# Transformer layer: modulated attention, gated convolution branch and feed-forward network

A Trainium2 kernel in Tile, and a series of changes to it. Each change is traced through the code, then its result is given.

The kernel builds a list of `units`, each with a load, an optional weight split and a piece of work, and emits them in one loop that issues loads and splits ahead of the work. Projection weights and activations are split into a high and a low F32R part, and PE adds three products per tile in PSUM. The head loads and normalizes `x` and `ctx`, computes the first two modulation vectors in eight groups, and interleaves key and value matmuls as queued `pieces`; the later units do the gates, attention, convolution, output projection and feed-forward part. Tiles come from tagged pools with fixed slot counts, such as four `mm`, two `aux` and one two-bank `big` tile in PSUM. PE and SP always follow program order, DVE does so in the head, the middle and two short late spans, and the framework's dependency tracking inserts the waits between engines and DMAs.

## The inputs

The reference program's inputs, by name, type and shape:

~~~text
x: float32 [1, 256, 2048]
c: float32 [1, 2048]
ctx: float32 [1, 256, 2048]
c_ctx: float32 [2048]
w_mod: float32 [1, 2048, 12288]
b_mod: float32 [1, 12288]
w_in: float32 [1, 2048, 11264]
attn_sink: float32 [1, 16]
conv_w: float32 [1, 31, 2048]
conv_b: float32 [1, 2048]
conv_norm_g: float32 [1, 2048]
conv_norm_b: float32 [1, 2048]
w_attn_proj: float32 [1, 2048, 2048]
w_conv_proj: float32 [1, 2048, 2048]
w_out: float32 [1, 2048, 2048]
ln1_g: float32 [1, 2048]
ln1_b: float32 [1, 2048]
w_ffn_in: float32 [1, 2048, 11264]
w_ffn_out: float32 [1, 5632, 2048]
ln2_g: float32 [1, 2048]
ln2_b: float32 [1, 2048]
~~~

## The kernel

This version passes the check below. Parts that the changes do not touch are left out, as marked.

~~~python
from contextlib import ExitStack
import numpy as np
import concourse.bass as bass
import concourse.tile as tile
from concourse import mybir
from concourse._compat import with_exitstack
F32 = mybir.dt.float32
F32R = mybir.dt.float32r
AF = mybir.ActivationFunctionType
OP = mybir.AluOpType
AX = mybir.AxisListType
ET = mybir.EngineType
PSUM = bass.MemoryType.PSUM
P = 128
SEQ = 256
D = 2048
KT = D // P
H = 16
HKV = 4
G = H // HKV
DH = 128
NK = 512
FF = 5632
NF = FF // P
TAPS = 31
PAD = TAPS // 2
GRID_W = 64
ALPHA = 2.0 ** 0.25
EPS = 1e-6
NEG = -1e30
SCALE = DH ** -0.5
OFF_K = H * DH
OFF_V = OFF_K + HKV * DH
OFF_A = OFF_V + HKV * DH
OFF_GT = OFF_A + D
OFF_GA = OFF_GT + D
OFF_GC = OFF_GA + D
LOADS = 4
HEAD_LOADS = 5
HEAD_SPLIT = 3
HEAD_MAN = 1
PIECES = {0: (3, 2, 2, 1, 0), 1: (1, 1, 2, 1, 1), 7: (3, 2, 2, 0, 0)}
V3 = (4, 0)
V4 = (4, 2)
RAWS = 3
TCKW = {}
SPLITS = 2
URGENT = 2000
BUDGET = (3.1, 2.9, 3.1, 3.1)
ROWS = (60, 35, 0, 45, 50, 70, 60, 25)
LN1_DVE = ((0, 2), ())
LN1_FROM = -1
LN1_TO = 1
LN1_MANUAL = {ET.PE, ET.SP, ET.DVE}
MANUAL = {ET.PE, ET.SP, ET.DVE}
MEMSET = 1
START_GAP = 1
ACT_TAPS = ()
Z_GAP = 4
LAST = 0
ROW_HALF = 1
EXTRA = 0.9
LATE = 5
FO_MAN = -1
LAST_COLS = ((0, 512), (512, 256), (768, 256))
OUT_COLS = (((0, 1024), (1024, 1024)), ((0, 512), (512, 512), (1024, 512), (1536, 256), (1792, 256)))
PE_ROWS = {"g1": 8}
ROW_GAP = 2
# ... lines 69 to 92 left out
def layer(ctx, tc, x, c, cx, c_ctx, w_mod, b_mod, w_in, attn_sink, conv_w, conv_b, conv_norm_g, conv_norm_b,
# ... lines 94 to 96 left out
    cp = ctx.enter_context(tc.tile_pool(name="cp", bufs=1))
    sb = ctx.enter_context(tc.tile_pool(name="sb", bufs=1))
    pp = ctx.enter_context(tc.tile_pool(name="pp", bufs=1, space=PSUM))
    ctx.enter_context(tc.manual_schedule(engines={ET.PE, ET.SP}))
    def t16(shape, name, dt=F32):
        return sb.tile(shape, dt, name=name, tag="t16", bufs=7)
    def t8(shape, name, dt=F32):
        return sb.tile(shape, dt, name=name, tag="t8", bufs=2)
    def sg(name, shape=(P, 512), dt=F32):
        return sb.tile(list(shape), dt, name=name, tag="sg", bufs=6)
    def small(n, name):
        return sb.tile([P, n], F32, name=name, tag="small" + name, bufs=2)
    def mm(name):
        return pp.tile([P, 512], F32, name=name, tag="mm", bufs=4)
    def aux(name):
        return pp.tile([P, 512], F32, name=name, tag="aux", bufs=2)
    def big(name):
        return pp.tile([P, 2, 512], F32, name=name, tag="big", bufs=1)
    flip = [0, True]
    def copy(o, i):
        flip[0] ^= 1
        if flip[0] or not flip[1]:
            act.activation(o, i, AF.Copy)
        else:
            dve.tensor_copy(o, i)
    def hi_lo(hi, lo, src):
        act.activation(hi, src, AF.Copy)
        dve.tensor_sub(lo, src, hi.bitcast(F32))
    cst = cp.tile([P, 1028], F32, name="cst")
    ident = cst[:, 0:128]
    ones = cst[:, 896:1024]
    sel = cst[:, 1024:1026]
    eps = cst[:, 1026:1027]
    rope_c = cst[:, 128:384].rearrange("p (t d) -> p t d", t=2)
    rope_s = cst[:, 384:640].rearrange("p (t d) -> p t d", t=2)
    masks = cst[:, 640:896].rearrange("p (t d) -> p t d", t=2)
    v1 = cp.tile([P, P], F32, name="v1")
    rows = lambda a: a.rearrange("o (k f) -> (o k) f", f=P)
    cc = cp.tile([32, P], F32, name="cc")
    sp.dma_start(cc[0:16], rows(c))
    sp.dma_start(cc[16:32], rows(c_ctx))
    sp.dma_start(cst[:, 0:128], consts[:, 0:128])
    act.dma_start(cst[:, 128:1028], consts[:, 128:1028])
    nsink = cp.tile([P, H], F32, name="nsink")
    sink = cp.tile([P, H], F32, name="sink")
    act.dma_start(v1[0:32], rows(b_mod[:, 0:2 * D]))
    vT = cp.tile([P, 112], F32, name="vT")
    cwT = cp.tile([P, 496], F32, name="cwT")
    csil = cp.tile([P, KT, 32], F32, name="csil")
    ones_d = cp.tile([P, P], F32, name="ones_d")
    shv = cp.tile([P, KT, 2], F32, name="shv")
    scv = cp.tile([P, KT, 2], F32, name="scv")
    mvx = cp.tile([P, 2, 2], F32, name="mvx")
    rsx = cp.tile([P, 2], F32, name="rsx")
    mvc = cp.tile([P, 2, 2], F32, name="mvc")
    rsc = cp.tile([P, 2], F32, name="rsc")
    mod2 = cp.tile([P, 2, KT], F32, name="mod2")
    AB = cp.tile([P, 2, KT], F32, name="AB")
    conv_bT, cn_gT, cn_bT, ln1_gT, ln1_bT = (vT[:, 32 + 16 * i:48 + 16 * i] for i in range(5))
    def rstd(r, var, tmp):
        dve.tensor_scalar(tmp[0], var, EPS, None, op0=OP.add)
        act.activation(tmp[1], tmp[0], AF.Sqrt)
        dve.reciprocal(r, tmp[1])
        dve.tensor_tensor(tmp[1], r, r, OP.mult)
        dve.scalar_tensor_tensor(tmp[1], tmp[0], -0.5, tmp[1], OP.mult, OP.mult)
        dve.scalar_tensor_tensor(r, tmp[1], 1.5, r, OP.add, OP.mult)
    def row_stats(xt, mv, r, name):
        st = sb.tile([P, 2, 4, 6], F32, name="st" + name, tag="st", bufs=2)
        for t in range(2):
            for q in range(4):
                dve.bn_stats(st[:, t, q, :], xt[:, t, 512 * q:512 * (q + 1)])
            dve.bn_aggr(mv[:, t, :], st[:, t])
        tm = small(4, "rs")
        rstd(r, mv[:, :, 1], (tm[:, 0:2], tm[:, 2:4]))
    units = []
    now = [0, False]
    later = {}
    def defer(f, cost, half=0, d=1):
        if now[1]:
            later.setdefault((now[0] + d, half), []).append((f, cost))
        else:
            f()
    def run_later(half):
        t = 0
        for f, cost in later.pop((now[0], half), ()):
            f()
            t += cost
        return t
    class Unit:
        pass
    def unit(kind, src, work, post=None, shape=(P, 4, 512)):
        u = Unit()
        u.kind, u.src, u.work, u.post, u.shape = kind, src, work, post, list(shape)
        u.after, u.fill, u.extra, u.keep = [], None, 0.0, False
        units.append(u)
        return u
    def wsrc(w, k0, c0, nk=4, ncol=512):
        return w[k0 * P:(k0 + nk) * P, c0:c0 + ncol].rearrange("(k p) n -> p k n", p=P)
    def emit_load(u, i):
# ... lines 196 to 200 left out
        for n in range(2):
            raw = sb.tile([P, h, u.shape[2]], F32, name=f"raw{i}{n}", tag="raw", bufs=2 * RAWS)
            sp.dma_start(raw, u.src[:, h * n:h * n + h])
            u.raw.append(raw)
    def emit_split(u, i, half, later=False):
        nk, nc_ = u.shape[1:]
        h = max(1, nk // 2)
        a = h * half
        if half == 0:
            u.hi, u.lo = [], []
            if u.keep:
                u.both = t16([P, 2, nk, nc_], f"hl{i}", F32R)
        if u.keep:
            hi, lo = u.both[:, 0, a:a + h], u.both[:, 1, a:a + h]
        else:
            hi = sb.tile([P, h, nc_], F32R, name=f"hi{i}_{a}", tag="whi", bufs=2 * SPLITS)
            lo = sb.tile([P, h, nc_], F32R, name=f"lo{i}_{a}", tag="wlo", bufs=2 * SPLITS)
        u.hi += [hi[:, k] for k in range(h)]
        u.lo += [lo[:, k] for k in range(h)]
        src = u.raw[half]
        with tc.high_priority(offset=URGENT):
            act.activation(hi, src, AF.Copy)
            if later:
                return lambda: dve.tensor_sub(lo, src, hi.bitcast(F32))
            dve.tensor_sub(lo, src, hi.bitcast(F32))
# ... lines 226 to 238 left out
    def mm_ws(ps, xh, xl, k0, u, first, last):
        for ct, ki in [(ct, ki) for a in (0, 2) for ct in range(4) for ki in (a, a + 1)]:
            cs = slice(P * ct, P * ct + P)
            o = ps[ct // 2][:, 256 * (ct % 2):256 * (ct % 2) + 256]
            if True:
                k = k0 + ki
                l = last and ki == 3
                pe.matmul(o, u.hi[ki][:, cs], xh[:, k, :], start=first and ki == 0 and ct % 2 == 0, stop=False,
                          skip_group_check=True)
                pe.matmul(o, u.hi[ki][:, cs], xl[:, k, :], start=False, stop=False, skip_group_check=True)
                pe.matmul(o, u.lo[ki][:, cs], xh[:, k, :], start=False, stop=l, skip_group_check=True)
    def chunk(lst, mul, w, c0, x2, post, name, rate=0, late=False):
        st = {}
        held = []
        for q in range(4):
            def work(u, q=q):
                if q == 0:
                    st["ps"] = [mm(f"{name}{i}") for i in range(2)]
                if not late:
                    mul(st["ps"], x2[0], x2[1], 4 * q, u, q == 0, q == 3)
                    return
                held.append(u)
                mul([st["ps"][0]], x2[0], x2[1], 4 * q, u, q == 0, q == 3, (0,))
                if q == 3:
                    post(st["ps"], 0)
                    for n, i in enumerate((2, 3, 0, 1)):
                        mul([st["ps"][1]], x2[0], x2[1], 4 * i, held[i], n == 0, n == 3, (1,))
                        if n == 1:
                            env["low"] = split_next()
                            ln1_rest(0, range(4))
                            env["low"] += split_next()
                    post(st["ps"], 1)
            u = unit("w", wsrc(w, 4 * q, c0), work, (lambda: post(st["ps"])) if q == 3 and not late else None)
            u.keep = late and q < 2
            lst.append(u)
            add_rows(rate)
    class Lazy:
        def __init__(self):
            self.v = [None, None]
        def __getitem__(self, i):
            return self.v[i]
    hT, hcT, aT, yT, mT, h2T = (Lazy() for _ in range(6))
    env = {}
    def load_x(src, name):
        xt = t16([P, 2, D], name)
        for t in range(2):
            sp.dma_start(xt[:, t, :], src[P * t:P * t + P, :])
        env[name] = xt
    def norm_x(name, mv, r):
        xt = env[name]
        row_stats(xt, mv, r, name)
        for t in range(2):
            dve.tensor_scalar(xt[:, t, :], xt[:, t, :], mv[:, t, 0:1], r[:, t:t + 1], op0=OP.subtract, op1=OP.mult)
        xT = t16([P, KT, SEQ], name + "T")
        for k2 in range(KT // 2):
            ps = mm(f"{name}t{k2}").rearrange("p (k s) -> p k s", k=2)
            for i in range(2):
                for t in range(2):
                    k = 2 * k2 + i
                    pe.transpose(ps[:, i, P * t:P * t + P], xt[:, t, P * k:P * k + P], ident)
            act.activation(xT[:, 2 * k2:2 * k2 + 2, :], ps, AF.Copy)
        env[name + "T"] = xT
    def vectors():
        ps = aux("cps")
        pe.transpose(ps[:, 0:32], cc, ident[0:32, 0:32])
        dve.memset(csil, 0.0)
        act.activation(csil[:, :, 0:2], ps[:, 0:32].rearrange("p (s k) -> p k s", s=2), AF.Silu)
    def vectors2():
        ps = mm("vps")
        pe.transpose(ps[:, 0:32], v1[0:32], ident[0:32, 0:32])
        dve.tensor_copy(vT[:, 0:32], ps[:, 0:32])
    def load_vectors():
        v2 = env["v2"] = sb.tile([P, 4, P], F32, name="v2", tag="sg", bufs=6)
        cw_rows = conv_w.rearrange("t (k f) -> (t k) f", f=P)
        for i, a in enumerate((conv_b, conv_norm_g, conv_norm_b, ln1_g, ln1_b)):
            act.dma_start(v1[16 * i:16 * i + 16], rows(a))
        act.dma_start(v2[:, 0:3, :], cw_rows[0:384].rearrange("(i p) f -> p i f", p=P))
        act.dma_start(v2[0:112, 3, :], cw_rows[384:496])
        act.dma_start(sink, bass.AP(tensor=attn_sink.tensor, offset=attn_sink.offset, ap=[[0, P], [1, H]]))
    def vectors3():
        ps = aux("vps3")
        pe.transpose(ps[:, 0:80], v1[0:80], ident[0:80, 0:80])
        dve.tensor_copy(vT[:, 32:112], ps[:, 0:80])
    def vectors4():
        v2 = env["v2"]
        ps = aux("vps2")
        for i in range(4):
            n = 128 if i < 3 else 112
            pe.transpose(ps[:, P * i:P * i + n], v2[0:n, i, :], ident[0:n, 0:n])
        dve.tensor_copy(cwT, ps[:, 0:496])
        dve.tensor_scalar(nsink, sink, -1.0, None, op0=OP.mult)
        dve.tensor_scalar(ones_d, ones, 1.0 / D, None, op0=OP.mult)
    def mod_head(k0, kind):
        st = {}
        c0 = (0, D)[kind] + P * k0
        def load(q):
            if f"wm{kind}" not in env:
                env[f"wm{kind}"] = t16([P, KT, 2 * P], f"wm{kind}")
            st["w"] = env[f"wm{kind}"]
            sp.dma_start(st["w"][:, 8 * q:8 * q + 8, :], wsrc(w_mod, 8 * q, c0, 8, 2 * P))
        def evac():
            st["a"] = sg(f"moda{k0}{kind}", (P, 2 * P))
            act.activation(st["a"], st["ps"][:, 0:2 * P], AF.Copy)
        def reduce():
            ps = aux(f"modr{k0}{kind}")
            for i in range(2):
                pe.matmul(ps[:, 2 * i:2 * i + 2], st["a"][:, P * i:P * i + P], sel, start=i == 0, stop=i == 1,
                          skip_group_check=True)
            ks = slice(k0, k0 + 2)
            bm = vT[:, 16 * kind + k0:16 * kind + k0 + 2].unsqueeze(2).to_broadcast([P, 2, 2])
            r = ps[:, 0:4].rearrange("p (k s) -> p k s", s=2)
            if kind == 0:
                dve.tensor_tensor(shv[:, ks, :], r, bm, OP.add)
            else:
                dve.scalar_tensor_tensor(scv[:, ks, :], r, 1.0, bm, OP.add, OP.add)
        us = []
        for q in range(2):
            def work(u, q=q):
                if q == 0:
                    st["ps"] = aux(f"mod{k0}{kind}")
                for i in range(8):
                    j = i % 4
                    pe.matmul(st["ps"][32 * j:32 * j + 32, 0:2 * P], csil[:, 8 * q + i, :], st["w"][:, 8 * q + i, :],
                              start=q == 0 and i < 4, stop=q == 1 and i >= 4, skip_group_check=True,
                              tile_position=(0, 32 * j))
            us.append(unit("f", lambda q=q: load(q), work, evac if q == 1 else None))
        return us, reduce
    def modulate(k0):
        if k0 == 0:
            hT.v = [t16([P, KT, SEQ], f"hhi", F32R), t16([P, KT, SEQ], f"hlo", F32R)]
        ks = slice(k0, k0 + 2)
        for s, src in ((1, "ctx"), (0, "x")):
            if s == 0:
                hi, lo = hT[0][:, ks, :], hT[1][:, ks, :]
            else:
                if k0 == 0:
                    env["hc"] = t8([P, 2, 2, 2, SEQ], "hc", F32R)
                hi, lo = (env["hc"][:, k0 // 2 % 2, i] for i in range(2))
            xT = env[src + "T"]
            tmp = sg(f"hm{s}{k0}", (P, 2, SEQ))
            for i in range(2):
                k = k0 + i
                dve.tensor_scalar(tmp[:, i, :], xT[:, k, :], scv[:, k, s:s + 1], shv[:, k, s:s + 1],
                                  op0=OP.mult, op1=OP.add)
            hi_lo(hi, lo, tmp)
    def rope(dst, ps, t):
# ... lines 385 to 387 left out
        dve.tensor_tensor(dv, v, cb, OP.mult)
        t2 = sg("rope")
        pv = ps.rearrange("p (h a f e) -> p h a f e", h=G, a=2, f=2)
        tv = t2.rearrange("p (h a f e) -> p h a f e", h=G, a=2, f=2)
# ... lines 392 to 395 left out
        dve.tensor_add(dst, dst, t2)
    pieces = []
    def run_pieces(n):
        for _ in range(min(n, len(pieces))):
            pieces.pop(0)()
    def kv_piece(u, k0, i, kind, s):
        k = k0 + i
        if s == 0:
            if k == 0:
                env[f"kv{kind}"] = [mm(f"kv{kind}{t}") for t in range(2)]
            ps, f, l = env[f"kv{kind}"], k == 0, k == KT - 1
            hi, lo = hT[0][:, k, :], hT[1][:, k, :]
        else:
            if i == 0:
                b = env["kvb"] = big(f"kvc{k0}{kind}")
            b = env["kvb"]
            ps, f, l = [b[:, 0, :], b[:, 1, :]], i == 0, i == 1
            hi, lo = (env["hc"][:, k0 // 2 % 2, z, i, :] for z in range(2))
        cs = slice(512 * kind, 512 * kind + 512)
        for t in range(2):
            ts = slice(P * t, P * t + P)
            pe.matmul(ps[t], hi[:, ts], u.hi[i][:, cs], start=f, stop=False, skip_group_check=True)
            pe.matmul(ps[t], hi[:, ts], u.lo[i][:, cs], start=False, stop=False, skip_group_check=True)
            pe.matmul(ps[t], lo[:, ts], u.hi[i][:, cs], start=False, stop=l, skip_group_check=True)
        if s == 1 and i == 1:
            if "kx" not in env:
                env["kx"] = t8([P, 2, 2, 512], "kx")
                kv = t16([P, 4096], "kvt")
                env["kT"] = kv[:, 0:2048].rearrange("p (h k) -> p h k", h=HKV)
                env["v"] = kv[:, 2048:4096].rearrange("p (k f) -> p k f", k=4)
            dst = env["kx"][:, 1] if kind == 0 else env["v"][:, 2:4, :]
            if k0 == 0:
                copy(dst, b)
            else:
                dve.tensor_add(dst, b, dst)
    def kv_unit(k0):
        order = ((0, 1), (0, 0), (1, 1), (1, 0))
        def work(u):
            for kind, s in order:
                for i in range(2):
                    pieces.append(lambda kind=kind, s=s, i=i: kv_piece(u, k0, i, kind, s))
        return unit("w", wsrc(w_in, k0, OFF_K, 2, 1024), work, shape=(P, 2, 1024))
    def kv_rope():
        kr = env["kr"] = env["kx"][:, 0]
        env["kc"] = env["kx"][:, 1]
        for t in range(2):
            act.activation(env["v"][:, t, :], env["kv1"][t], AF.Copy)
        for t in range(2):
            rope(kr[:, t, :], env["kv0"][t], t)
    def kv_finish():
        flip[1] = False
        for s, src in enumerate((env["kr"], env["kc"])):
            for t in range(2):
                ps = aux(f"kt{s}{t}").rearrange("p (h k) -> p h k", h=HKV)
                for h in range(HKV):
                    pe.transpose(ps[:, h, :], src[:, t, DH * h:DH * h + DH], ident)
                copy(env["kT"][:, :, 256 * s + P * t:256 * s + P * t + P], ps)
    def q_post(j, ps):
        if j == 0:
            s1, s2 = t16([P, 4096], "scr1"), t8([P, 2048], "scr2")
            env["p"] = s1[:, 0:2048].rearrange("p (h k) -> p h k", h=G)
            env["pT"] = s1[:, 2048:4096].rearrange("p (k q) -> p k q", k=4)
            env["qT"] = s2[:, 0:1024].rearrange("p (h s) -> p h s", h=G)
            env["qr"] = s2[:, 1024:2048].rearrange("p (t f) -> p t f", t=2)
            env["at"] = t16([P, H, SEQ], "at")
        for t in range(2):
            defer(lambda t=t: rope(env["qr"][:, t, :], ps[t], t), 2.4, 1)
    def q_transpose():
        for h2 in range(2):
            ps = aux("qt").rearrange("p (h s) -> p h s", h=2)
            for i in range(2):
                for t in range(2):
                    h = 2 * h2 + i
                    pe.transpose(ps[:, i, P * t:P * t + P], env["qr"][:, t, DH * h:DH * h + DH], ident)
            copy(env["qT"][:, 2 * h2:2 * h2 + 2, :], ps)
    def scores(j, b, h2):
        ps = big(f"s{j}{b}{h2}")
        p = env["p"]
        for i in range(2):
            pe.matmul(ps[:, i, :], env["qT"][:, 2 * h2 + i, P * b:P * b + P], env["kT"][:, j, :], start=True, stop=True)
        sm = small(10, "sm")
        ks = slice(P * (1 - b), P * (1 - b) + P)
        h0 = G * j + 2 * h2
        def first():
# ... lines 480 to 487 left out
        def second():
            dve.tensor_add(sm[:, 6:8], sm[:, 6:8], sm[:, 4:6])
            dve.reciprocal(sm[:, 8:10], sm[:, 6:8])
            for i in range(2):
                act.activation(p[:, 2 * h2 + i, :], p[:, 2 * h2 + i, :], AF.Copy, scale=sm[:, 8 + i:9 + i])
        defer(first, 1.9)
        defer(second, 0.2, 0, 2)
    def p_transpose(h2):
        for h in (2 * h2, 2 * h2 + 1):
            ps = aux(f"pt{h}").rearrange("p (k q) -> p k q", k=4)
            for kt in range(4):
                pe.transpose(ps[:, kt, :], env["p"][:, h, P * kt:P * kt + P], ident)
            copy(env["pT"][:, :, P * h:P * h + P], ps)
# ... lines 501 to 507 left out
    def split_attn():
        aT.v = [t16([P, H, SEQ], "ahi", F32R), t16([P, H, SEQ], "alo", F32R)]
        for q in range(4):
            ks = slice(4 * q, 4 * q + 4)
            defer(lambda ks=ks: hi_lo(aT[0][:, ks, :], aT[1][:, ks, :], env["at"][:, ks, :]), 1.15, q % 2, 1 + q // 2)
# ... lines 513 to 515 left out
        def place(k):
            k -= KT - n
            return k // (n // 4), 4 - n // 4 + k % (n // 4)
        def start():
            acc = t8([P, D], name)
            env[name] = acc
            (nc.gpsimd if MEMSET else dve).memset(acc, 0.0)
            act.dma_start(acc[0:1, :], b_mod[:, c0:c0 + D])
        rows_start[name] = start
        def work(u, k):
            acc = env[name]
            for n in range(2):
                a = acc[:, D // 2 * n:D // 2 * n + D // 2]
                dve.scalar_tensor_tensor(a, u.raw[n].rearrange("p a b -> p (a b)"), csil[:, k, 0:1], a, OP.mult,
                                         OP.add)
# ... lines 531 to 538 left out
        def make(k):
            if k >= KT - n:
                j, q = place(k)
                return unit("p", wsrc(w_mod, 4 * q, c0 + 512 * j), lambda u: work_pe(u, k))
            return unit("m", w_mod[k * P:(k + 1) * P, c0:c0 + D].rearrange("p (a b) -> p a b", a=4),
                        lambda u: work(u, k))
        return make
    def mod_bcast(name):
        acc = env[name]
        def piece(j):
            ps = aux(name + f"b{j}")
            js = slice(512 * j, 512 * j + 512)
            pe.matmul(ps, ones, acc[:, js], start=True, stop=True)
            act.activation(acc[:, js], ps, AF.Copy)
        return [lambda j=j: piece(j) for j in range(4)]
# ... lines 554 to 564 left out
    def gt_post(j, ps):
        env[f"sg{j}"] = []
        for i in range(2):
            s = sg(f"gt{j}{i}")
            act.activation(s, ps[i], AF.Sigmoid)
            env[f"sg{j}"].append(s)
# ... lines 571 to 579 left out
        def mul():
            for i in range(2):
                dve.tensor_tensor(u[:, 2 * i:2 * i + 2, PAD:PAD + SEQ], ps[i].rearrange("p (k s) -> p k s", k=2),
                                  env[f"sg{j}"][i].rearrange("p (k s) -> p k s", k=2), OP.mult)
            env["glu_done"] = j + 1
        defer(mul, 1.2)
    def conv(j):
# ... lines 587 to 589 left out
        while taps or held:
# ... lines 591 to 603 left out
            if taps:
                tap = taps.pop(0)
                for ct in range(4):
# ... lines 607 to 613 left out
                    yield 0.4
    def col_sum(src, t):
        for i in range(2):
            ks = slice(4 * i, 4 * i + 4)
# ... lines 618 to 622 left out
    def col_mean(t, name):
        ps = aux(name)[:, 0:SEQ]
        pe.matmul(ps, ones_d, t[:, 0, :], start=True, stop=True)
        env[name] = ps
# ... lines 627 to 661 left out
        def scale(q):
            ks = slice(4 * q, 4 * q + 4)
            dve.tensor_tensor(y[:, ks, :], y[:, ks, :], r.unsqueeze(1).to_broadcast([P, 4, SEQ]), OP.mult)
            for k in range(4 * q, 4 * q + 4):
                act.activation(y[:, k, :], y[:, k, :], AF.Silu, bias=cn_bT[:, k:k + 1], scale=cn_gT[:, k:k + 1])
# ... lines 667 to 686 left out
    def finish_background():
        for _ in bg:
            for f in end_of_slot:
                f()
            end_of_slot.clear()
    def ap_post(j, ps):
        if j == 0:
            env["m1"] = t16([P, KT, SEQ], "m1")
        for i in range(2):
            def mul(i=i, ks=slice(4 * j + 2 * i, 4 * j + 2 * i + 2)):
                dve.tensor_tensor(env["m1"][:, ks, :].rearrange("p k s -> p (k s)"), ps[i], env[f"sga{j}"][i], OP.mult)
            defer(mul, 0.6)
    def gc_post(j, ps):
        if j == 0:
            env["gc"] = t16([P, KT, SEQ], "gc")
        for i in range(2):
            ks = slice(4 * j + 2 * i, 4 * j + 2 * i + 2)
            act.activation(env["gc"][:, ks, :].rearrange("p k s -> p (k s)"), ps[i], AF.Sigmoid)
    def cp_post(j, ps):
        if j == 0:
            mT.v = [t16([P, KT, SEQ], "mhi", F32R), t16([P, KT, SEQ], "mlo", F32R)]
        for i in range(2):
            def merge(i=i, ks=slice(4 * j + 2 * i, 4 * j + 2 * i + 2)):
                g = env["gc"][:, ks, :].rearrange("p k s -> p (k s)")
                m = env["m1"][:, ks, :].rearrange("p k s -> p (k s)")
                dve.tensor_tensor(g, ps[i], g, OP.mult)
                dve.tensor_add(m, m, g)
            def parts(ks=slice(4 * j + 2 * i, 4 * j + 2 * i + 2)):
                hi_lo(mT[0][:, ks, :], mT[1][:, ks, :], env["m1"][:, ks, :])
            defer(merge, 1.2, 0)
            defer(parts, 0.6, 1)
    def reload_x():
        load_x(x, "z")
    def renorm_x():
        z = env["z"]
        for t in range(2):
            defer(lambda t=t: dve.tensor_scalar(z[:, t, :], z[:, t, :], mvx[:, t, 0:1], rsx[:, t:t + 1],
                                                op0=OP.subtract, op1=OP.mult), 1.2, t, Z_GAP)
    def residual(z, c0, nc_, ps, g, t, st=None, alpha=ALPHA):
        js = slice(c0, c0 + nc_)
        tmp = sg(f"res{t}", (P, nc_))
# ... lines 728 to 736 left out
    def wo_post(j, ps, t=None):
        if j == 0:
            env["st1"] = sb.tile([P, 2, 4, 6], F32, name="st1", tag="st", bufs=2)
# ... lines 740 to 742 left out
        else:
            residual(env["z"], 512 * j, 512, ps[t], env["g1"], t, env["st1"])
            ln1(t)
    def aggr(st, t):
        mv, r, tm = small(2, "mv"), small(1, "r"), small(2, "rs1")
        dve.bn_aggr(mv, st[:, t])
        rstd(r, mv[:, 1:2], (tm[:, 0:1], tm[:, 1:2]))
        return mv, r
    def ln1(t):
# ... lines 752 to 758 left out
        if t == 1:
            for q in range(4):
                env["low"].pop(0)()
                ln1_rest(1, (q,))
    def ln1_rest(t, qs_):
        assert env["ab"]
        z, ts = env["z"], slice(P * t, P * t + P)
# ... lines 766 to 781 left out
    def ab():
        dve.scalar_tensor_tensor(AB[:, 0, :], mod2[:, 1, :], 1.0, ln1_gT, OP.add, OP.mult)
        dve.scalar_tensor_tensor(AB[:, 1, :], mod2[:, 1, :], 1.0, ln1_bT, OP.add, OP.mult)
        dve.tensor_add(AB[:, 1, :], AB[:, 1, :], mod2[:, 0, :])
        env["ab"] = True
    def bcast_rows(a, b, name):
        t = t16([P, 2, D], name)
        for i, s in enumerate((a, b)):
            act.dma_start(t[:, i, :], bass.AP(tensor=s.tensor, offset=s.offset, ap=[[0, P], [1, D]]))
        env[name] = t
    def x_new(t):
        z, l = env["z"], env["ln1"]
        dve.tensor_tensor(z[:, t, :], z[:, t, :], l[:, 0, :], OP.mult)
        dve.tensor_tensor(z[:, t, :], z[:, t, :], l[:, 1, :], OP.add)
    def hidden(k):
        return env["hid"][k // KT][:, k % KT, :]
# ... lines 798 to 805 left out
    def fu_post(j, ps):
        for i in range(2):
            k = 4 * j + 2 * i
            o = env["hid"][k // KT][:, k % KT:k % KT + 2, :].rearrange("p k s -> p (k s)")
            dve.tensor_tensor(o, ps[i], env[f"sgf{j}"][i], OP.mult)
# ... lines 811 to 814 left out
        def work(u):
            if first:
                if hf == 0:
                    env["fo0"] = [[mm(f"fo0{t}{j}") for j in range(2)] for t in range(2)]
                else:
                    b = big("fo1")
                    env["fo1"] = [[b[:, 0, :], b[:, 1, :]], [aux("fo10"), aux("fo11")]]
            fo = env[f"fo{hf}"]
            if late:
                i = q - (nq - LATE)
                if i == 0:
                    env["held"] = []
                    env["hr"] = [t8([P, 2, 4, SEQ], "hr0", F32R)]
                if i == 2:
                    env["hr"].append(t16([P, 2, 2 * LATE - 4, SEQ], "hr1", F32R))
                b, n = (env["hr"][0], 2 * i) if i < 2 else (env["hr"][1], 2 * i - 4)
                hr = [b[:, s, n:n + 2, :] for s in range(2)]
            else:
                hr = [sg(f"hr{hf}{q}{i}", (P, 2, SEQ), F32R) for i in range(2)]
            hi_lo(hr[0], hr[1], env["hid"][k // KT][:, k % KT:k % KT + 2, :])
            if not late:
                if hf == 1 and q == nq - LATE - 1:
                    mm_as(fo[:1], hr[0], hr[1], 0, u, False, False, (0,), nk=2, cols=(0, 1))
                    mm_as([[fo[1][0]]], hr[0], hr[1], 0, u, False, False, (1,), nk=2, cols=(0,))
                    mm_as([[fo[1][1]]], hr[0], hr[1], 0, u, False, True, (1,), nk=2, cols=(1,))
                    return
                mm_as(fo, hr[0], hr[1], 0, u, first, last, nk=2, cols=(0, 1))
                return
            env["held"].append((u, hr))
            if i == 1:
                residual(env["z"], 1536, 512, fo[1][1], env["g2"], 1)
            mm_as(fo[:1], hr[0], hr[1], 0, u, first, last, (0,), nk=2, cols=(0, 1))
            if last:
                for j in range(2):
                    fo_res(1, 0, j)
                ln2(0)
                for c0, n in LAST_COLS:
                    cs = slice(c0, c0 + n)
                    o = fo[1][0] if c0 == 0 else mm(f"fol{c0}")[:, 0:n]
                    for v, h in env["held"]:
                        for ki in range(2):
                            ts = slice(P, 2 * P)
                            f, l = c0 > 0 and v is env["held"][0][0] and ki == 0, v is u and ki == 1
                            pe.matmul(o, h[0][:, ki, ts], v.hi[ki][:, cs], start=f, stop=False,
                                      skip_group_check=True)
                            pe.matmul(o, h[0][:, ki, ts], v.lo[ki][:, cs], start=False, stop=False,
                                      skip_group_check=True)
                            pe.matmul(o, h[1][:, ki, ts], v.hi[ki][:, cs], start=False, stop=l,
                                      skip_group_check=True)
                    residual(env["z"], 1024 + c0, n, o, env["g2"], 1, env["st2"], ALPHA if c0 == 0 else None)
                ln2(1)
# ... lines 866 to 868 left out
    def fo_res(hf, t, j):
        if "st2" not in env:
            env["st2"] = sb.tile([P, 2, 8, 6], F32, name="st2", tag="st2", bufs=1)
        residual(env["z"], 1024 * hf + 512 * j, 512, env[f"fo{hf}"][t][j], env["g2"], t, env["st2"])
    def ln2(t):
# ... lines 874 to 876 left out
        def first(q):
            hs = slice(512 * q, 512 * q + 512)
            dve.scalar_tensor_tensor(z[:, t, hs], z[:, t, hs], mv[:, 0:1], l[:, 0, hs], OP.subtract, OP.mult)
# ... lines 880 to 890 left out
        for c0, n in OUT_COLS[t]:
            hs = slice(c0, c0 + n)
            dve.scalar_tensor_tensor(z[:, t, hs], z[:, t, hs], r, l[:, 1, hs], OP.mult, OP.add)
            sp.dma_start(out[P * t:P * t + P, hs], z[:, t, hs])
    rows_make = {n: mod_row(n, D * i) for n, i in (("g1", 2), ("sh2", 3), ("sc2", 4), ("g2", 5))}
    rows_left = [(n, k) for n in ("g1", "sh2", "sc2", "g2") for k in range(KT)]
    rows_done = {"g1": lambda: mod_bcast("g1"), "sh2": lambda: mod_cols("sh2", mod2[:, 0, :]),
                 "sc2": lambda: mod_cols("sc2", mod2[:, 1, :]) + [lambda: defer(ab, 0.3)], "g2": lambda: mod_bcast("g2")}
    plan = []
    due = [0, 0]
    def plan_start(name):
        plan.extend([rows_start[name]] + [None] * START_GAP)
        due[1] = len(plan)
    plan_start("g1")
    def add_rows(rate):
        due[0] += rate
        due[1] -= 1
        if plan:
            f = plan.pop(0)
            if f:
                units[-1].after.append(f)
        if due[0] >= 100 and due[1] < 0 and rows_left and (rows_left[0][0] != "g2" or "ffn" in env):
            due[0] -= 100
            n, k = rows_left.pop(0)
            rows_make[n](k)
            if k == KT - 1:
                if n == "g1":
                    plan_start("sh2")
                plan.extend([None] * ROW_GAP + [lambda f=f, n=n: later_done(n, f) for f in range(5)])
                if n in ("sh2", "sc2"):
                    plan_start("sc2" if n == "sh2" else "g2")
    pieces_of = {}
    def later_done(n, i):
        if n not in pieces_of:
            pieces_of[n] = rows_done[n]()
        if i < len(pieces_of[n]):
            pieces_of[n][i]()
    def call(f):
        return unit("call", lambda: None, lambda u: f())
    call(vectors)
    unit("call", lambda: load_x(x, "x"), lambda u: None)
    unit("call", lambda: load_x(cx, "ctx"), lambda u: None)
    call(lambda: norm_x("x", mvx, rsx))
    for gi in range(KT // 2):
        us, red0 = mod_head(2 * gi, 0)
        if gi == 0:
            call(lambda: (norm_x("ctx", mvc, rsc), vectors2()))
        us1, red1 = mod_head(2 * gi, 1)
        us = us + us1
        for i, u in enumerate(us):
            u.after.append(lambda i=i, n=PIECES.get(gi, PIECES[0]): run_pieces(n[i]))
        us1[0].after.append(red0)
        def end(gi=gi, red1=red1):
            run_pieces(PIECES.get(gi, PIECES[0])[4])
            red1()
            modulate(2 * gi)
        if gi == 2:
            us[0].after.append(load_vectors)
        if gi == V3[0]:
            us[V3[1]].after.append(vectors3)
        if gi == V4[0]:
            us[V4[1]].after.append(vectors4)
        call(end)
        kv_unit(2 * gi)
    HEAD = len(units)
    call(lambda: run_pieces(100))
    if V3[0] > 7:
        call(vectors3)
    if V4[0] > 7:
        call(vectors4)
    call(kv_rope)
    call(lambda: dve.memset(csil[:, :, 1:2], 0.0))
    glu, qs, pairs, gcu, cpu, wou, ffn, fo = ([] for _ in range(8))
    def glu_chunk(j, rate):
        chunk(glu, mm_ws, w_in, OFF_GT + 512 * j, hT, lambda ps: gt_post(j, ps), f"gt{j}", rate)
        chunk(glu, mm_ws, w_in, OFF_A + 512 * j, hT, lambda ps: a_post(j, ps), f"a{j}", rate)
    for j in range(3):
        glu_chunk(j, ROWS[min(j, 1)])
    for j in range(4):
        chunk(qs, mm_as, w_in, 512 * j, hT, lambda ps, j=j: q_post(j, ps), f"q{j}", ROWS[2])
    glu_chunk(3, ROWS[2])
    def ga(j):
        chunk(pairs, mm_ws, w_in, OFF_GA + 512 * j, hT, lambda ps: gt_post(f"a{j}", ps), f"ga{j}", ROWS[3])
    def ap(j):
        chunk(pairs, mm_ws, w_attn_proj, 512 * j, aT, lambda ps: ap_post(j, ps), f"ap{j}", ROWS[3])
    for f, j in ((ga, 0), (ap, 0), (ga, 1), (ap, 1), (ga, 2), (ap, 2), (ga, 3), (ap, 3)):
        f(j)
    for j in range(4):
        chunk(gcu, mm_ws, w_in, OFF_GC + 512 * j, hT, lambda ps, j=j: gc_post(j, ps), f"gc{j}", ROWS[4])
    for j in range(4):
        if j == 3:
            unit("call", lambda: load_x(x, "z"), lambda u: renorm_x())
        chunk(cpu, mm_ws, w_conv_proj, 512 * j, yT, lambda ps, j=j: cp_post(j, ps), f"cp{j}", ROWS[5])
    for j in range(4):
        chunk(wou, mm_as, w_out, 512 * j, mT, lambda ps, t=None, j=j: wo_post(j, ps, t), f"wo{j}", ROWS[6],
              late=j == 3)
    assert rows_left[0] == ("g2", 0) , (rows_left[0], due)
# ... lines 988 to 991 left out
    for hf in range(2):
        for q in range(NF // 2):
            fo.append(ffn_out_unit(hf, q))
    glu[0].after.append(kv_finish)
    seq = qs + glu[24:] + pairs
    todo = [[] for _ in range(32)]
# ... lines 998 to 1005 left out
    for u, t in zip(seq, todo):
        for n, f, a in sorted(t, key=lambda x: x[0]):
            u.after.append(lambda f=f, a=a: f(*a))
            u.extra += (3.5, 1.7, 1.8, 1.8)[n]
    seq[24].after.append(split_attn)
    for us, n in ((glu[8:24], 0), (qs + glu[24:], 1), (pairs, 2), (gcu, 3)):
        for u in us:
            u.fill = n
    pairs[-1].after.append(lambda: env.update(ap_done=True))
    gcu[-1].after.append(lambda: finish_background())
    ffn[8].after.append(lambda: bcast_rows(ln1_g, ln1_b, "ln1"))
    ffn[16].after.append(lambda: x_new(0))
    ffn[18].after.append(lambda: x_new(1))
    fo[1].after.append(lambda: bcast_rows(ln2_g, ln2_b, "ln2"))
    for i in range(4):
        fo[NF // 2 + 1 + 2 * i].after.append(lambda i=i: fo_res(0, i // 2, i % 2))
    state = {"split": 0}
    def split_next():
        n = state["split"]
        state["split"] += 1
        return [emit_split(units[n], n, h, True) for h in range(2)]
    loaded = ahead = 0
    mid = ExitStack()
    if HEAD_MAN:
        mid.enter_context(tc.manual_schedule(engines=MANUAL))
    for i, u in enumerate(units):
        if i == HEAD and HEAD_MAN:
            mid.close()
        if u is glu[8] and MANUAL:
            mid.enter_context(tc.manual_schedule(engines=MANUAL))
            now[1] = True
        if u is (cpu[0], wou[0], wou[12], ffn[0])[LAST] and MANUAL:
            mid.close()
            now[1] = False
            for h in sorted(later):
                for f, _ in later[h]:
                    f()
            later.clear()
        if u is wou[LN1_FROM]:
            mid.enter_context(tc.manual_schedule(engines=LN1_MANUAL))
        if u is ffn[LN1_TO]:
            mid.close()
        if u is fo[FO_MAN]:
            mid.enter_context(tc.manual_schedule(engines=LN1_MANUAL))
        while loaded < len(units) and (loaded <= i or ahead < (HEAD_LOADS if loaded < HEAD else LOADS)):
            emit_load(units[loaded], loaded)
            ahead += units[loaded].kind != "call"
            loaded += 1
        ahead -= u.kind != "call"
        split = max(state["split"], i)
        halves = []
        while u is not wou[-1] and split < (min(loaded, HEAD) if i < HEAD - 1 else loaded) and (u.kind not in "mp" or not now[1]) and (
                sum(v.kind == "w" for v in units[i:split]) < SPLITS if now[1] else split < i + (SPLITS if i >= HEAD else HEAD_SPLIT)):
            if units[split].kind == "w":
                halves += [(units[split], split, 0), (units[split], split, 1)]
            split += 1
        state["split"] = split
        spent = 0.0
        for h in range(2):
            for v in halves[:1] if h == 0 else halves[1:]:
                emit_split(*v)
            if u.kind == "w":
                spent += run_later(h)
            if h == ROW_HALF and now[1] and u.kind == "w" and i + 1 < loaded and units[i + 1].kind == "m":
                units[i + 1].work(units[i + 1])
                units[i + 1].work = lambda u: None
                spent += 2.3
        if u.fill is not None:
            fill[0] = u.fill
            run_background(BUDGET[u.fill] + u.extra * EXTRA - spent)
        with tc.high_priority(offset=0 if u.kind == "m" else URGENT):
            u.work(u)
            if u.post:
                u.post()
            for f in u.after + end_of_slot:
                f()
            end_of_slot.clear()
        now[0] += u.kind == "w"
    mid.close()
_INS = ['x', 'c', 'ctx', 'c_ctx', 'w_mod', 'b_mod', 'w_in', 'attn_sink', 'conv_w', 'conv_b', 'conv_norm_g',
        'conv_norm_b', 'w_attn_proj', 'w_conv_proj', 'w_out', 'ln1_g', 'ln1_b', 'w_ffn_in', 'w_ffn_out', 'ln2_g',
        'ln2_b']
_OUT = (SEQ, D)
def kernel(**inputs):
# ... lines 1090 to 1093 left out
    for name in _INS:
# ... lines 1095 to 1097 left out
        args.append(nc.dram_tensor(f"in_{name}_dram", a.shape, F32, kind="ExternalInput").ap())
    arrays["consts_dram"] = constants()
    args.append(nc.dram_tensor("consts_dram", arrays["consts_dram"].shape, F32, kind="ExternalInput").ap())
    args.append(nc.dram_tensor("out_0_dram", _OUT, F32, kind="ExternalOutput").ap())
# ... lines 1102 to 1106 left out
~~~

## The check

Each version is built for the chip and then run in the instruction-level simulator with its race detector on. The run must end, and the outputs must be finite and agree with the reference within bounds. A version can fail by a data race (a PSUM bank conflict among them), a semaphore race, a deadlock, NaN or inf, wrong values, a read of memory that it has not written, or a refusal by the build. The simulator fills memory that was never written with NaN and refuses most reads of bytes that still belong to an earlier tile. Tile gives a tile its slot at its first write; tiles of one tag take their slots in the order in which the code first writes them, while other ready work may be reordered; a deadlock over slots is found when the kernel is built.

## Change 1, to the kernel above

This one passes the check and is taken as given; a later change starts from it.

~~~diff
--- before.py
+++ after.py
@@ -363,11 +363,12 @@
                               tile_position=(0, 32 * j))
             us.append(unit("f", lambda q=q: load(q), work, evac if q == 1 else None))
         return us, reduce
-    def modulate(k0):
-        if k0 == 0:
+    def modulate(k0, srcs=(1, 0)):
+        if hT[0] is None:
             hT.v = [t16([P, KT, SEQ], f"hhi", F32R), t16([P, KT, SEQ], f"hlo", F32R)]
         ks = slice(k0, k0 + 2)
-        for s, src in ((1, "ctx"), (0, "x")):
+        for s in srcs:
+            src = ("x", "ctx")[s]
             if s == 0:
                 hi, lo = hT[0][:, ks, :], hT[1][:, ks, :]
             else:
~~~

## Change 2, to the kernel above

~~~diff
--- before.py
+++ after.py
@@ -39,9 +39,12 @@
 HEAD_LOADS = 5
 HEAD_SPLIT = 3
 HEAD_MAN = 1
-PIECES = {0: (3, 2, 2, 1, 0), 1: (1, 1, 2, 1, 1), 7: (3, 2, 2, 0, 0)}
-V3 = (4, 0)
-V4 = (4, 2)
+HEAD_ENG = {ET.PE, ET.SP, ET.DVE, ET.Activation}
+KV0_RUN = 0
+KV0_SPLIT = 0
+PIECES = {0: (3, 2, 2, 1, 0), 1: (1, 1, 2, 1, 1), 7: (3, 2, 1, 0, 0)}
+V3 = (4, 1)
+V4 = (5, 1)
 RAWS = 3
 TCKW = {}
 SPLITS = 2
~~~

This change adds three constants, runs one piece fewer in the last head group, and moves `vectors3` and `vectors4` to later units. Two things are to be checked: whether the pieces left over after the last group still find their `hc` half and their `whi` and `wlo` tiles intact, and whether `v2` can keep its `sg` slot until the later `vectors4` without blocking other `sg` tiles.

Group 1 runs six of eight queued pieces and groups 2 to 6 run eight of ten, so group 7 starts with ten. With `(3, 2, 1, 0, 0)` it runs six and leaves four of `k0` = 12: the `kind` 1 context pair and the `kind` 1 `x` pair. The context pair reads `env["hc"][:, k0 // 2 % 2, ...]`, half 0; `modulate(14)` writes half 1, and no later call writes half 0. The units of `k0` = 12 and 14 hold two `whi` and two `wlo` slots each, filling four of four. The next weight unit, `glu[0]` at index 56, is split at index 55, after `run_pieces(100)` at index 53 has issued all twelve pieces.

`load_vectors` fills `v2` after the first unit of group 2, and `vectors4` now reads it after the second unit of group 5. In between each group writes two `moda` and two `hm` tiles, and each one's last reader is emitted before the next one's first write. So `v2` holds one of six `sg` slots and the others need one at a time. `vps3` and `vps2` come after `evac` has emptied the group's `aux` accumulator, and nothing in the head reads `cwT`, `nsink` or `ones_d`.

Verdict: it passes the check.

Result: the version passed the check.

## Change 3, on top of change 2

~~~diff
--- before.py
+++ after.py
@@ -287,20 +287,61 @@
         for t in range(2):
             sp.dma_start(xt[:, t, :], src[P * t:P * t + P, :])
         env[name] = xt
-    def norm_x(name, mv, r):
-        xt = env[name]
-        row_stats(xt, mv, r, name)
-        for t in range(2):
-            dve.tensor_scalar(xt[:, t, :], xt[:, t, :], mv[:, t, 0:1], r[:, t:t + 1], op0=OP.subtract, op1=OP.mult)
-        xT = t16([P, KT, SEQ], name + "T")
-        for k2 in range(KT // 2):
-            ps = mm(f"{name}t{k2}").rearrange("p (k s) -> p k s", k=2)
-            for i in range(2):
-                for t in range(2):
-                    k = 2 * k2 + i
-                    pe.transpose(ps[:, i, P * t:P * t + P], xt[:, t, P * k:P * k + P], ident)
-            act.activation(xT[:, 2 * k2:2 * k2 + 2, :], ps, AF.Copy)
-        env[name + "T"] = xT
+    class Norm:
+        def __init__(self, name, mv, r):
+            self.name, self.mv, self.r = name, mv, r
+            self.x = env[name]
+            self.st = sb.tile([P, 2, 4, 6], F32, name="st" + name, tag="st", bufs=2)
+            self.tm = small(4, "rs")
+        def stats(self, t, qs_=range(4)):
+            for q in qs_:
+                dve.bn_stats(self.st[:, t, q, :], self.x[:, t, 512 * q:512 * (q + 1)])
+        def root(self, t):
+            a, b = self.tm[:, 2 * t:2 * t + 1], self.tm[:, 2 * t + 1:2 * t + 2]
+            dve.bn_aggr(self.mv[:, t, :], self.st[:, t])
+            dve.tensor_scalar(a, self.mv[:, t, 1:2], EPS, None, op0=OP.add)
+            act.activation(b, a, AF.Sqrt)
+        def norm(self, t):
+            a, b, r = self.tm[:, 2 * t:2 * t + 1], self.tm[:, 2 * t + 1:2 * t + 2], self.r[:, t:t + 1]
+            dve.reciprocal(r, b)
+            dve.tensor_tensor(b, r, r, OP.mult)
+            dve.scalar_tensor_tensor(b, a, -0.5, b, OP.mult, OP.mult)
+            dve.scalar_tensor_tensor(r, b, 1.5, r, OP.add, OP.mult)
+            for h in range(2):
+                hs = slice(D // 2 * h, D // 2 * h + D // 2)
+                dve.tensor_scalar(self.x[:, t, hs], self.x[:, t, hs], self.mv[:, t, 0:1], r,
+                                  op0=OP.subtract, op1=OP.mult)
+        def turn(self, t):
+            if t == 0:
+                env[self.name + "T"] = t16([P, KT, SEQ], self.name + "T")
+            for q in range(4):
+                ps = mm(f"{self.name}t{t}{q}")
+                for i in range(4):
+                    k = 4 * q + i
+                    pe.transpose(ps[:, P * i:P * i + P], self.x[:, t, P * k:P * k + P], ident)
+                act.activation(env[self.name + "T"][:, 4 * q:4 * q + 4, P * t:P * t + P],
+                               ps.rearrange("p (k s) -> p k s", k=4), AF.Copy)
+    def norm_x():
+        nx, nc_ = env["nx"], env["nc"] = Norm("x", mvx, rsx), Norm("ctx", mvc, rsc)
+        nx.stats(0)
+        nx.root(0)
+        nx.norm(0)
+        nx.turn(0)
+        nx.stats(1)
+        nx.root(1)
+        nc_.stats(0, (0,))
+        nx.norm(1)
+        nx.turn(1)
+        nc_.stats(0, (1, 2, 3))
+        nc_.root(0)
+        nc_.stats(1)
+        nc_.norm(0)
+        nc_.root(1)
+        nc_.norm(1)
+    def turn_ctx():
+        env["nc"].turn(0)
+        env["nc"].turn(1)
+        vectors2()
     def vectors():
         ps = aux("cps")
         pe.transpose(ps[:, 0:32], cc, ident[0:32, 0:32])
@@ -366,11 +407,12 @@
                               tile_position=(0, 32 * j))
             us.append(unit("f", lambda q=q: load(q), work, evac if q == 1 else None))
         return us, reduce
-    def modulate(k0):
-        if k0 == 0:
+    def modulate(k0, srcs=(1, 0)):
+        if hT[0] is None:
             hT.v = [t16([P, KT, SEQ], f"hhi", F32R), t16([P, KT, SEQ], f"hlo", F32R)]
         ks = slice(k0, k0 + 2)
-        for s, src in ((1, "ctx"), (0, "x")):
+        for s in srcs:
+            src = ("x", "ctx")[s]
             if s == 0:
                 hi, lo = hT[0][:, ks, :], hT[1][:, ks, :]
             else:
@@ -437,6 +479,8 @@
             for kind, s in order:
                 for i in range(2):
                     pieces.append(lambda kind=kind, s=s, i=i: kv_piece(u, k0, i, kind, s))
+            if k0 == 0:
+                run_pieces(KV0_RUN)
         return unit("w", wsrc(w_in, k0, OFF_K, 2, 1024), work, shape=(P, 2, 1024))
     def kv_rope():
         kr = env["kr"] = env["kx"][:, 0]
@@ -933,11 +977,11 @@
     call(vectors)
     unit("call", lambda: load_x(x, "x"), lambda u: None)
     unit("call", lambda: load_x(cx, "ctx"), lambda u: None)
-    call(lambda: norm_x("x", mvx, rsx))
+    call(norm_x)
     for gi in range(KT // 2):
         us, red0 = mod_head(2 * gi, 0)
         if gi == 0:
-            call(lambda: (norm_x("ctx", mvc, rsc), vectors2()))
+            call(turn_ctx)
         us1, red1 = mod_head(2 * gi, 1)
         us = us + us1
         for i, u in enumerate(us):
@@ -946,7 +990,14 @@
         def end(gi=gi, red1=red1):
             run_pieces(PIECES.get(gi, PIECES[0])[4])
             red1()
-            modulate(2 * gi)
+            if gi > 0:
+                modulate(2 * gi)
+                return
+            emit_split(units[KV0], KV0, 0)
+            modulate(0, (1,))
+            emit_split(units[KV0], KV0, 1)
+            modulate(0, (0,))
+            state["split"] = KV0 + 1
         if gi == 2:
             us[0].after.append(load_vectors)
         if gi == V3[0]:
@@ -955,6 +1006,8 @@
             us[V4[1]].after.append(vectors4)
         call(end)
         kv_unit(2 * gi)
+        if gi == 0:
+            KV0 = len(units) - 1
     HEAD = len(units)
     call(lambda: run_pieces(100))
     if V3[0] > 7:
@@ -1030,7 +1083,7 @@
     loaded = ahead = 0
     mid = ExitStack()
     if HEAD_MAN:
-        mid.enter_context(tc.manual_schedule(engines=MANUAL))
+        mid.enter_context(tc.manual_schedule(engines=HEAD_ENG))
     for i, u in enumerate(units):
         if i == HEAD and HEAD_MAN:
             mid.close()
@@ -1058,7 +1111,7 @@
         split = max(state["split"], i)
         halves = []
         while u is not wou[-1] and split < (min(loaded, HEAD) if i < HEAD - 1 else loaded) and (u.kind not in "mp" or not now[1]) and (
-                sum(v.kind == "w" for v in units[i:split]) < SPLITS if now[1] else split < i + (SPLITS if i >= HEAD else HEAD_SPLIT)):
+                sum(v.kind == "w" for v in units[i:split]) < SPLITS if now[1] else split < i + (SPLITS if i >= HEAD else KV0_SPLIT if split <= KV0 else HEAD_SPLIT)):
             if units[split].kind == "w":
                 halves += [(units[split], split, 0), (units[split], split, 1)]
             split += 1
~~~

This change interleaves the normalization of `x` and `ctx` through a `Norm` class, splits the first key-value unit inside `end`, and schedules the head's ScalarE in program order. Two things are to be checked: whether `units[KV0]` is loaded before `end` and split exactly once, and whether ScalarE's order under `HEAD_ENG` forms no cycle with the other engines and the releases of `mm`, `sg` and `t16` slots.

`kv_unit(0)` is unit 10, so `KV0` is 10. At `i` = 0 the load loop runs until `ahead` reaches 5, which units 4, 5, 7, 8 and 10 supply, so both `raw` halves are requested long before `end` at 9. For `split <= KV0` the bound is `i + KV0_SPLIT`, which is `i`, so the loop splits nothing up to there. `end` emits half 0, then half 1, and sets `state["split"]` to 11; the split loop never reaches unit 10 again.

Under `HEAD_ENG` PE, SP, DVE and ScalarE all follow the code, so every data wait points to earlier code, and a slot wait does too if live tiles fit. In the code each `turn` tile is copied out before the next `mm` tile; all sixteen and `vps` precede the four `kv0` and `kv1` tiles. For `sg`, one `moda` or `hm` tile plus `v2` makes two of six. For `t16`, `x` and `ctx` end with their `turn` calls, leaving `wm0`, `wm1`, `xT`, `ctxT`, the two `hT` tiles and `kvt`: seven of seven. `st` and `smallrs` have two tiles each for two slots.

Verdict: it passes the check.

Result: the version passed the check.

## Change 4, on top of change 1

~~~diff
--- before.py
+++ after.py
@@ -39,9 +39,9 @@
 HEAD_LOADS = 5
 HEAD_SPLIT = 3
 HEAD_MAN = 1
-PIECES = {0: (3, 2, 2, 1, 0), 1: (1, 1, 2, 1, 1), 7: (3, 2, 2, 0, 0)}
-V3 = (4, 0)
-V4 = (4, 2)
+PIECES = {0: (2, 2, 2, 1, 1), 1: (0, 1, 1, 1, 1), 7: (2, 2, 2, 1, 1)}
+FIRST_RUN = 4
+CTX_AT = 1
 RAWS = 3
 TCKW = {}
 SPLITS = 2
@@ -429,13 +429,23 @@
                 copy(dst, b)
             else:
                 dve.tensor_add(dst, b, dst)
+    def kv_pieces(u, k0, order):
+        for kind, s in order:
+            for i in range(2):
+                pieces.append(lambda kind=kind, s=s, i=i: kv_piece(u, k0, i, kind, s))
     def kv_unit(k0):
-        order = ((0, 1), (0, 0), (1, 1), (1, 0))
         def work(u):
-            for kind, s in order:
-                for i in range(2):
-                    pieces.append(lambda kind=kind, s=s, i=i: kv_piece(u, k0, i, kind, s))
+            if k0 == 0:
+                env["kv0u"] = u
+                kv_pieces(u, 0, ((0, 0), (1, 0)))
+                run_pieces(FIRST_RUN)
+            else:
+                kv_pieces(u, k0, ((0, 1), (0, 0), (1, 1), (1, 0)))
         return unit("w", wsrc(w_in, k0, OFF_K, 2, 1024), work, shape=(P, 2, 1024))
+    def start_ctx():
+        norm_x("ctx", mvc, rsc)
+        modulate(0, (1,))
+        kv_pieces(env["kv0u"], 0, ((0, 1), (1, 1)))
     def kv_rope():
         kr = env["kr"] = env["kx"][:, 0]
         env["kc"] = env["kx"][:, 1]
@@ -930,35 +940,33 @@
         return unit("call", lambda: None, lambda u: f())
     call(vectors)
     unit("call", lambda: load_x(x, "x"), lambda u: None)
-    unit("call", lambda: load_x(cx, "ctx"), lambda u: None)
-    call(lambda: norm_x("x", mvx, rsx))
+    call(lambda: (norm_x("x", mvx, rsx), vectors2()))
     for gi in range(KT // 2):
         us, red0 = mod_head(2 * gi, 0)
-        if gi == 0:
-            call(lambda: (norm_x("ctx", mvc, rsc), vectors2()))
         us1, red1 = mod_head(2 * gi, 1)
         us = us + us1
+        if gi == 1:
+            at = units.index(us[CTX_AT])
+            call(start_ctx)
+            units.insert(at, units.pop())
         for i, u in enumerate(us):
             u.after.append(lambda i=i, n=PIECES.get(gi, PIECES[0]): run_pieces(n[i]))
         us1[0].after.append(red0)
         def end(gi=gi, red1=red1):
             run_pieces(PIECES.get(gi, PIECES[0])[4])
             red1()
-            modulate(2 * gi)
+            modulate(2 * gi, (0,) if gi == 0 else (1, 0))
         if gi == 2:
             us[0].after.append(load_vectors)
-        if gi == V3[0]:
-            us[V3[1]].after.append(vectors3)
-        if gi == V4[0]:
-            us[V4[1]].after.append(vectors4)
+        if gi == 4:
+            us[0].after.append(vectors3)
+            us[2].after.append(vectors4)
         call(end)
         kv_unit(2 * gi)
+        if gi == 0:
+            unit("call", lambda: load_x(cx, "ctx"), lambda u: None)
     HEAD = len(units)
     call(lambda: run_pieces(100))
-    if V3[0] > 7:
-        call(vectors3)
-    if V4[0] > 7:
-        call(vectors4)
     call(kv_rope)
     call(lambda: dve.memset(csil[:, :, 1:2], 0.0))
     glu, qs, pairs, gcu, cpu, wou, ffn, fo = ([] for _ in range(8))
~~~

This change moves the load of `ctx` behind the first `kv_unit`, postpones normalizing and modulating it until the second head group, and runs the first `x` pieces of the key-value projection before that. Two things are to be checked: whether the `k0 == 0` context pieces write `kx` and `v` before any later piece adds to them, and whether `norm_x("ctx", mvc, rsc)` can obtain `mm` slots at its new place alongside `kv0` and `kv1`.

`start_ctx` queues the four context pieces of `k0` = 0 at the second place of group 1. `kv_unit(2)` appends its eight pieces only after that group's `end`, and `run_pieces` takes them with `pieces.pop(0)`. The `copy(dst, b)` of `k0` = 0 for `kx` and `v` would thus precede every `dve.tensor_add(dst, b, dst)`, so the first place holds.

The tag `mm` has `bufs=4`. `kv_unit(0)` now calls `run_pieces(FIRST_RUN)` with 4, which issues the `x` pieces of both kinds. At `k == 0` these create two tiles for `kv0` and two for `kv1`, four of four slots. They accumulate until `k == KT - 1` and are last read in `kv_rope`, so none is released inside the head.

`start_ctx` comes three units later and calls `norm_x`, whose first PE transpose writes a new `mm` tile, `ctxt0`. That transpose waits for a `kv` slot; the slot waits for `kv_rope`; `kv_rope` waits for the matmuls of `k` = 15; and these stand behind the transpose on PE, which `tc.manual_schedule` keeps in program order. The circle is closed, and the build cannot place the tile.

Verdict: it deadlocks.

Result: the version deadlocked.

~~~text
DeadlockException: Deadlock detected!
Tile ctxt0_310 (needed by I-311, InstMatmult from kernel.py::298) is waiting for a slot of tag 'mm' of pool 'pp' (bufs=4); all of that tag's slots are held by kv00_247, kv01_248, kv10_261, kv11_262.
If the tiles on a line above must be live at the same time, raise bufs= for their tag or give some of them another tag.
  line 1111, in kernel: with tile.TileContext(nc, **TCKW) as tc:
~~~
